# A change to a kernel

A Trainium2 kernel in raw Bass. Each change is traced through the code before it is run; then its result is given, and at the end why.

## The inputs

From the reference program:

~~~python
D_MODEL = 1024
BATCH = 1
SEQ = 256
DEPTH = 2
DEC_BATCH = 8
DEC_SEQ = 8
PAST_LEN = 1024
PAGE_SIZE = 128
BRANCH_W = 512
N_BRANCH = 4
A_HEADS = 4
A_DK = 128
A_DV = 128
B_HEADS = 8
B_Q_RANK = 384
B_KV_RANK = 256
B_NOPE = 64
B_ROPE = 32
B_VDIM = 64
C_CH = 512
C_WIDTH = 31
D_HEADS = 4
D_DK = 128
D_DV = 128
FFN_HIDDEN = -(-8 * D_MODEL // (3 * 256)) * 256
CHUNK = 128
Q_BLOCK = 128
ROPE_BASE = 10000.0
LN_EPS = 1e-5
RMS_EPS = 1e-6
DEEPNORM_ALPHA = (2 * DEPTH) ** 0.25
DEEPNORM_BETA = (8 * DEPTH) ** -0.25
CACHE_W = B_KV_RANK + B_ROPE
IN_SIZES = (A_HEADS * A_DK, A_HEADS * A_DK, A_HEADS * A_DV, A_HEADS * A_DV, A_HEADS, A_HEADS,
            B_Q_RANK, B_KV_RANK, B_ROPE,
            2 * C_CH,
            D_HEADS * D_DK, D_HEADS * D_DK, D_HEADS * D_DV, D_HEADS * D_DV,
            N_BRANCH * D_MODEL)
IN_OFFSETS = tuple(int(o) for o in np.cumsum(IN_SIZES)[:-1])
N_IN = int(sum(IN_SIZES))
A_F_OFFSET = IN_OFFSETS[4]
~~~

The reference program's inputs, by name, type and shape:

~~~text
x_prompt: float32 [1, 256, 1024]
x_sample: float32 [8, 8, 1024]
cache_mla: float32 [2, 80, 128, 288]
state_mlstm_C: float32 [2, 8, 4, 128, 128]
state_mlstm_n: float32 [2, 8, 4, 128]
state_mlstm_m: float32 [2, 8, 4]
state_conv: float32 [2, 8, 30, 512]
state_ret: float32 [2, 8, 4, 128, 128]
page_table: int32 [8, 8]
c_prompt: float32 [1, 1024]
c_sample: float32 [8, 1024]
w_ada: float32 [2, 1024, 6144]
b_ada: float32 [2, 6144]
w_in: float32 [2, 1024, 9896]
b_in: float32 [2, 9896]
mla_q_norm: float32 [2, 384]
mla_w_uq: float32 [2, 384, 768]
mla_kv_norm: float32 [2, 256]
mla_w_uk: float32 [2, 256, 8, 64]
mla_w_uv: float32 [2, 256, 8, 64]
conv_w: float32 [2, 31, 512]
conv_b: float32 [2, 512]
conv_ln_g: float32 [2, 512]
conv_ln_b: float32 [2, 512]
w_branch: float32 [2, 4, 512, 1024]
w_out: float32 [2, 1024, 1024]
ln1_g: float32 [2, 1024]
ln1_b: float32 [2, 1024]
w_ffn1: float32 [2, 1024, 2816]
w_ffn3: float32 [2, 1024, 2816]
w_ffn2: float32 [2, 2816, 1024]
ln2_g: float32 [2, 1024]
ln2_b: float32 [2, 1024]
~~~

## The kernel

This version passes the check below. Parts that the changes do not touch are left out, as marked.

~~~python
from contextlib import ExitStack
import numpy as np
import concourse.bass as bass
from concourse import mybir
from concourse.alu_op_type import AluOpType as ALU
F32 = mybir.dt.float32
F32R = mybir.dt.float32r
I32 = mybir.dt.int32
ACT = mybir.ActivationFunctionType
AX = mybir.AxisListType.X
P = 128
D_MODEL, SEQ, DEPTH, NB, TS, PAST, PAGE = 1024, 256, 2, 8, 8, 1024, 128
NS = NB * TS
T = SEQ + NS
KC = D_MODEL // P
H = 4
# ... lines 17 to 20 left out
FT = HID // P
# ... lines 22 to 24 left out
LN_EPS, RMS_EPS = 1e-5, 1e-6
QSCALE = P ** -0.5
BSCALE = (NOPE + ROPE) ** -0.5
NEG = -1.0e30
TOK = [(0, 128), (128, 128), (256, NS)]
W = 129
SAMP = slice(SEQ, T)
# ... lines 32 to 64 left out
BLOCKS += [("out", i) for i in range(4)] + FFN[:1] + [("ada", 20)] + FFN[1:2] + [("ada", 23)] + FFN[2:] + STAGED
# ... lines 66 to 72 stand in the diff
    for _b in BLOCKS[8:] if _l else BLOCKS:
        if (_l, _b) in ORDER or _b in STAGED:
            continue
        ORDER.append((_l, _b))
# ... lines 77 to 83 stand in the diff
TILES = (["small", "kv0", "kv1", "bq0", "bq1", "bq2"] + [f"{x}{i}" for x in ("aq", "ak", "av", "ao", "ca", "cg", "dq", "dk", "dv", "dg") for i in range(4)]
         + [f"g{n}_{i}" for n in range(4) for i in range(8)])
BIAS = {n: 48 + i for i, n in enumerate(TILES)}
SM = {}
# ... lines 88 to 91 left out
NSM = _at
# ... lines 93 to 153 left out
    c["eps"] = np.tile(np.array([[LN_EPS, RMS_EPS, 1.0, 0.0]], f), (P, 1))
# ... lines 155 to 167 left out
        self.waited, self.last = {}, {}
        self.layer = 0
    def sem(self, name):
        if name not in self.sems:
            self.sems[name] = self.ctx.enter_context(self.nc.semaphore(name))
        return self.sems[name]
    def ev(self, name, label, by=1, layer=None):
        key = name, self.layer if layer is None else layer, label
        self.total[name] = self.total.get(name, 0) + by
        assert key not in self.value, key
        self.value[key] = self.total[name]
        self.last[name.split("_")[0]] = (name, self.total[name])
        return self.sem(name), by
    def at(self, name, label, layer=None):
        return self.sem(name), self.known[name, self.layer if layer is None else layer, label] if self.known else 1
    def times(self, name, each, layer=None):
        return self.sem(name), each * ((self.layer if layer is None else layer) + 1)
def decoder_program(nc, a, known):
    ctx = ExitStack()
    with ctx:
        place = {}
# ... lines 189 to 193 left out
        C = Counts(nc, ctx, known)
        ev, at, times = C.ev, C.at, C.times
# ... lines 196 to 201 left out
        def cs(name):
            o, n = CAT[name]
            return const[:, o:o + n]
        ident, gather = cs("ident"), cs("gather")
        ones = cs("causal")[:, P:2 * P]
        smallw = sb("smallw", [P, NSM])
        def sw(name, i=0, n=1):
            o = (SM[name] if name in SM else BIAS[name]) + i
            return smallw[:, o:o + n]
        x = sb("x", [P, KC, T])
        u = sb("u", [P, KC, T])
        acc = sb("acc", [P, KC, T])
        ring = sb("ring", [P, RING, 2048])
# ... lines 215 to 217 left out
        mod = sb("mod", [P, 48, 9])
# ... lines 219 to 226 left out
        gt = sb("gt", [P, 4, T])
        tmp = sb("tmp", [P, 2, T])
        std = sb("std", [P, T])
        stats = sb("stats", [P, 128])
        pages = sb("pages", [1, NB * NPG], I32)
        wh = sb("wh", [P, 2, 1024], F32R)
# ... lines 233 to 245 left out
        vtok = part(3 * H * W, dict(n=3, h=H, d=W), "n h d")
# ... lines 247 to 251 left out
        qz = part(2 * 544, None, None)
        hh0 = used[0] - 2 * 512 - 2 * 544 - 3 * 512
        grow = part(6 * T, dict(r=6, t=T), "r t", start=hh0)[0:4]
        r4 = part(T, None, None, start=hh0 + 6 * T)
# ... lines 256 to 269 left out
        uhi, ulo = over("uhi", [P, KC, T], "u"), over("ulo", [P, KC, T], "x")
        wlx = over("wlx", [P, RING, 2048], "ring")
# ... lines 272 to 277 stand in the diff
        vlat = accf[:, 0:1024].rearrange("p (n f) -> p n f", n=2)
# ... lines 279 to 295 left out
        taps_ps = ctx.enter_context(nc.psum_tensor("taps_ps", [P, 512], F32))
# ... lines 297 to 301 left out
        def landed(eng, block, layer=None):
# ... lines 303 to 312 left out
        with nc.Block() as block:
            block_end = {}
            @block.tensor
            def _(pe):
# ... lines 317 to 331 left out
                def last_use(g, sem, name, layer=None):
                    block_end[g] = (sem, name, C.layer if layer is None else layer)
                for C.layer in range(DEPTH):
# ... lines 335 to 340 left out
                    def halves_tile(o, hi, q, n, name):
                        def low(k):
                            return nc.tensor.matmul(o, wlx[:, n % RING, k * P:(k + 1) * P], uhi[:, k, :], start=False, stop=False)
                        for first in (0, KC // 2):
                            half = range(first, first + KC // 2)
# ... lines 346 to 357 left out
                            if not first:
                                pe.wait_ge(*at("dve_u", "low"))
                                for k in half:
# ... lines 361 to 381 stand in the diff
                        low = wlx[:, n % RING, j * KC * P:(j + 1) * KC * P]
# ... lines 383 to 396 left out
                            nc.tensor.matmul(o, hi[:, k * P:(k + 1) * P], xl[:, k, :], start=False, stop=False).then_inc(*ev("pe_h", (q, j)))
                            nc.tensor.matmul(o, low[:, k * P:(k + 1) * P], xh[:, k, :], start=False, stop=True).then_inc(*ev("pe_z", name))
# ... lines 399 to 404 left out
                        for k in range(KC):
                            last = nc.tensor.matmul(o, low[:, k * P:(k + 1) * P], xh[:, k, :], start=False, stop=k == KC - 1)
                        last.then_inc(*ev("pe_z", name))
# ... lines 408 to 413 stand in the diff
                            else:
                                split_tile(q, n, j, name, free[j], uhi, ulo)
# ... lines 416 to 419 left out
                    def turn(p, layer=None):
                        layer = C.layer if layer is None else layer
                        turned[layer] = 2 * p + 2
                        pe.wait_ge(*at("act_mod", 2 * p + 1, layer))
                        ps = bank("m", ("adaT", p), ("dve_mod", ("sum", p)), layer)
                        for j in range(4):
                            last = nc.tensor.transpose(ps[:, j * P:(j + 1) * P], rowb[:, j // 2, j % 2 * P:(j % 2 + 1) * P], ident)
                        last.then_inc(*ev("pe_m", ("adaT", p), layer=layer))
                    def condition(i, layer):
                        if ("ada", i) in STAGED:
                            pe.wait_ge(*times("in_staged", 16 * len(STAGED), layer))
# ... lines 431 to 437 stand in the diff
                        last.then_inc(*ev("pe_z", ("ada", i), layer=layer))
                        if n is not None:
                            last_use(n, "pe_z", ("ada", i), layer)
                    def ada(a0, a1, through=True, layer=None):
                        layer = C.layer if layer is None else layer
                        for i in range(a0, a1):
                            condition(i, layer)
                            if i % 2 == 0 and turned[layer] < i:
                                turn(i // 2 - 1, layer)
                        if through:
                            turn(a1 // 2 - 1, layer)
# ... lines 449 to 456 left out
                    in_tiles(("small", "kv0"), [("dve_s", "kr"), ("act_b", ("sq", 0))], first=True)
# ... lines 458 to 620 left out
                            nc.tensor.transpose(ps[0:tn, 0:100], r4[0:100, t0:t0 + tn], ident[0:100, 0:100]).then_inc(*ev("pe_m", ("g4T", t)))
# ... lines 622 to 701 left out
                        nc.tensor.transpose(ps[0:NS, 0:NS], pb[0:NS, b % 2, 512:576], ident[0:NS, 0:NS]).then_inc(*ev("pe_m", ("snT", b)))
# ... lines 703 to 760 left out
                        def go():
                            if b >= 1:
                                sample_back(b - 1)
                            if b < NB:
                                sample_turn(b)
                            if b == CONV_NORM:
                                channel_sum("conv var", sqc, 4, ("act_cy", ("sq", 3)), ("act_cy", "std"))
                        return go
                    def at_the_end(b):
                        def go():
                            if b < NB:
                                sample_values(b)
                            else:
                                sample_out()
# ... lines 775 to 786 left out
                    def mean_part(which, k):
                        if k == 0:
                            bank("m", ("strips", which), ("act_n", ("strips", which)))
                        pe.wait_ge(*at("dve_r", ("r", which, k)))
                        g = 32 * (k % 4)
                        return nc.tensor.matmul(banks[C.layer, ("strips", which)][g:g + 32, 0:T], ones[:, 0:32], u[:, k, :], start=k < 4, stop=k >= 4)
                    def norm_mean(which, meanwhile=None):
                        for k in range(KC // 2, KC):
                            last = mean_part(which, k)
                        last.then_inc(*ev("pe_m", ("strips", which)))
                        if meanwhile:
# ... lines 798 to 814 stand in the diff
# ... lines 815 to 907 left out
                    def last_sums():
                        pe.wait_ge(*at("act_n", ("sqs", 2)))
                        ps = bank("m", ("var", 2), ("dve_r", ("xn", 2, KC - 1)))
                        nc.tensor.matmul(ps[:, 0:T], gather, std[:], start=True, stop=False)
                        pe.wait_ge(*at("dve_r", ("mu", 2, KC - 1)))
                        group("m", ("rest", 2), ("dve_r", ("mu all", 2)), [(ones, u[:, KC - 1, :])])
# ... lines 914 to 920 stand in the diff
                                pe.wait_ge(*at("dve_f", j))
                            if i % 16 == 0:
                                hi, lo = ffn_weights(FT + i // 16)
# ... lines 924 to 930 stand in the diff
                            elif i % 16 == 15:
                                last.then_inc(*ev("pe_z", ("ffn2", i // 16)))
# ... lines 933 to 946 stand in the diff
                    layer = C.layer if layer is None else layer
                    return a[name][(slice(layer, layer + 1),) + tuple(slice(None) for _ in range(len(a[name].shape) - 1))]
# ... lines 949 to 964 left out
                def load_small(layer):
                    sp.dma_start(smallw[:, 0:SM["ln2g"]], of(dram("small", layer), "p f")[:, 0:SM["ln2g"]]).then_inc(C.sem("in_small"), 16)
                def load_last_norm(layer):
                    sp.dma_start(smallw[:, SM["ln2g"]:], of(dram("small", layer), "p f")[:, SM["ln2g"]:]).then_inc(C.sem("in_ln2"), 16)
# ... lines 969 to 975 stand in the diff
# ... lines 976 to 1058 left out
                        sp.dma_start(x[:], a["o_y"] if C.layer else a["x"]).then_inc(C.sem("in_x"), 16)
# ... lines 1060 to 1067 left out
            def _(act):
                for C.layer in range(DEPTH):
                    def go(sem, label, out, in_, func, **kw):
                        in_turn(act, "act")
                        return nc.scalar.activation(out, in_, func, **kw).then_inc(*ev(sem, label))
# ... lines 1073 to 1075 left out
                    def m(name):
                        act.wait_ge(*at("pe_m", name))
                        return banks[C.layer, name]
# ... lines 1079 to 1088 left out
                    def high(q, halves=(0, 1), layer=None):
# ... lines 1090 to 1106 left out
                    if C.layer == 0:
                        act.wait_ge(pre["pre_c"], 16)
                        nc.scalar.activation(siluc[:, :, 0:9], mod[:, 0:KC, :], ACT.Silu).then_inc(pre["pre_act"], 1)
# ... lines 1110 to 1116 stand in the diff
                                if n // 4 == first // 4:
                                    act.wait_ge(*at("pe_z", ("ada", i)))
# ... lines 1119 to 1127 left out
                            for k in range(first, first + KC // 2):
                                prompt_high(k)
                                if k == first:
                                    act.wait_ge(*at("dve_u", ("s2", first)))
                                    go("act_uh", ("samples", first), uhi[:, first:first + KC // 2, SAMP], samples[:, first:first + KC // 2, :], ACT.Copy)
                        high(0, (1,))
# ... lines 1134 to 1143 stand in the diff
                    for i, name in enumerate(("kv0", "kv1", "bq0", "bq1", "bq2")):
# ... lines 1145 to 1147 left out
                        go("act_b", ("z", i), ckv[:, i, :] if i < 2 else bqz[:, i - 2, :], ps[:, 0:T], ACT.Identity, bias=sw(name))
                        go("act_b", ("sq", i), sq5[:, i, :], ps[:, 0:T], ACT.Square, bias=sw(name))
# ... lines 1150 to 1155 stand in the diff
                    for r in range(2):
                        go("act_q", ("qr", r), qr[:, r, :], z(("uq", 4 + r))[:, 0:T], ACT.Copy)
# ... lines 1158 to 1167 left out
                    def prompt_exp(h):
                        for i in range(2):
                            act.wait_ge(*at("dve_pa", ("nm", h, i)))
                            go("act_pa", ("e", h, i), pp[:, i, 0:(i + 1) * P], pp[:, i, 0:(i + 1) * P], ACT.Exp,
                               bias=stats[:, 4 + i:5 + i], scale=BSCALE, accum_out=stats[:, 8 + i:9 + i])
# ... lines 1173 to 1378 left out
                    def squares(which):
                        for k in range(KC):
                            act.wait_ge(*at("dve_r", ("mu", which, k)))
                            nc.scalar.activation(acc[:, k, :], u[:, k, :], ACT.Square).then_inc(*ev("act_n", ("sq", which, k)))
                        go("act_n", ("std", which), std[:], m(("var", which))[:, 0:T], ACT.Sqrt, bias=cs("eps")[:, 0:1], scale=1.0 / D_MODEL)
# ... lines 1384 to 1452 left out
                            ada(a_, a_ + 1, C.layer + 1)
# ... lines 1454 to 1480 stand in the diff
                    def V():
                        in_turn(dve, "dve")
                        return nc.vector
# ... lines 1484 to 1486 left out
                    def m(name):
                        dve.wait_ge(*at("pe_m", name))
                        return banks[C.layer, name]
# ... lines 1490 to 1501 left out
                    def modulate_halves():
                        def per_batch(v):
                            return v[:, :, 1:9].rearrange("p k (b t) -> p k b t", t=1).to_broadcast([P, KC // 2, NB, TS])
                        samples = taps_ps[:, :].rearrange("p (k t) -> p k t", k=KC)
                        for first in (0, KC // 2):
# ... lines 1507 to 1512 left out
                            V().tensor_scalar_add(sc, sc, 1.0).then_inc(*ev("dve_u", ("sc", first)))
                            dve.wait_ge(*at("dve_u", ("sc", first)))
                            dve.wait_ge(pre["pre_x"], 16)
                            ds = samples[:, half, :].rearrange("p k (b t) -> p k b t", b=NB)
                            V().tensor_tensor(ds, x[:, half, SAMP].rearrange("p k (b t) -> p k b t", b=NB), per_batch(sc), ALU.mult).then_inc(*ev("dve_u", ("s1", first)))
                            dve.wait_ge(*at("dve_u", ("s1", first)))
                            V().tensor_tensor(ds, ds, per_batch(sh), ALU.add).then_inc(*ev("dve_u", ("s2", first)))
                            if first:
                                dve.wait_ge(*at("act_hq", (0, 0)))
                                V().tensor_tensor(low_ring(SPLIT[0])[:, 0:512], ring_of(SPLIT[0])[:, 0:512], wh[:, 0, 0:512], ALU.subtract).then_inc(*ev("dve_u", "low"))
# ... lines 1523 to 1525 left out
                                V().tensor_scalar(held[k], x[:, k, 0:SEQ], mod[:, KC + k, 0:1], mod[:, k, 0:1], ALU.mult, ALU.add).then_inc(*ev("dve_u", ("p", k)))
                            dve.wait_ge(*at("act_uh", ("samples", first)))
                            V().tensor_tensor(ulo[:, half, SAMP], samples[:, half, :], uhi[:, half, SAMP], ALU.subtract).then_inc(*ev("dve_ul", ("samples", first)))
                            for k in mine:
                                dve.wait_ge(*at("act_uh", k))
# ... lines 1531 to 1553 stand in the diff
                    if C.layer == 0:
                        nc.vector.memset(siluc[:, :, 9:32], 0.0).then_inc(pre["pre_dve"], 1)
# ... lines 1556 to 1563 stand in the diff
                    V().tensor_scalar_add(grow[:, 0, :], ps[0:4, 0:T], sw("small")[0:4]).then_inc(*ev("dve_s", "i"))
                    V().tensor_scalar_add(grow[:, 5, :], ps[32:36, 0:T], sw("small")[32:36]).then_inc(*ev("dve_s", "f"))
                    V().tensor_scalar_add(krz[64:96, :], ps[64:96, 0:T], sw("small")[64:96]).then_inc(*ev("dve_s", "kr"))
# ... lines 1567 to 1652 left out
                            V().tensor_tensor(pp[:, i, 0:n], m(("ps", h, i))[:, 0:n], cs("negP")[:, 256 - n:256], ALU.add).then_inc(*ev("dve_pa", ("s", h, i)))
# ... lines 1654 to 1969 left out
                    for k in range(KC):
                        gated(1, k // 4 * 4, k % 4)
# ... lines 1972 to 1977 stand in the diff
                        mean = m(("mean", 2))
                        V().scalar_tensor_tensor(out=u[:, d, :], in0=mean[:, 0:T], scalar=part, in1=u[:, d, :], op0=ALU.mult, op1=ALU.add
                                               ).then_inc(*ev("dve_r", "ax centred"))
# ... lines 1981 to 1986 stand in the diff
                                        ALU.mult).then_inc(*ev("dve_r", ("g", 2, d)))
# ... lines 1988 to 1990 left out
                        nc.vector.tensor_tensor(u[:, d, SAMP], ps[:, SAMP], u[:, d, SAMP], ALU.add).then_inc(*ev("dve_r", ("mu", 2, d)))
                    def variance_late():
                        dve.wait_ge(*at("act_n", "rest squared"))
                        V().scalar_tensor_tensor(out=tmp[:, 1, :], in0=m(("var", 2))[:, 0:T], scalar=1.0 / D_MODEL, in1=gt[:, 1, :], op0=ALU.mult,
                                               op1=ALU.subtract).then_inc(*ev("dve_r", ("var", 2)))
                        rest = m(("rest", 2))
# ... lines 1997 to 2006 left out
                            nc.vector.tensor_scalar_mul(x[:, half, :], x[:, half, :], ALPHA).then_inc(*ev("dve_r", ("ax", half.start)))
# ... lines 2008 to 2017 left out
                            nc.vector.tensor_tensor(u[:, d, SAMP], ps[:, SAMP], x[:, d, SAMP], ALU.add).then_inc(*ev("dve_r", ("r", 1, d)))
                    def residual(which, name, g, src_x, split=None):
                        for d in range(KC):
                            if split:
# ... lines 2022 to 2028 stand in the diff
                            dve.wait_ge(*at("dve_mod", 11 if which == 1 else 23))
                            nc.vector.tensor_scalar_mul(ps[:, 0:SEQ], ps[:, 0:SEQ], mod[:, g + d, 0:1]).then_inc(*ev("dve_r", ("gp", which, d)))
# ... lines 2031 to 2039 left out
                    def centre(which):
                        ps = m(("mean", which))
                        for k in range(KC):
                            nc.vector.scalar_tensor_tensor(out=u[:, k, :], in0=ps[:, 0:T], scalar=-1.0 / D_MODEL, in1=u[:, k, :], op0=ALU.mult,
                                                   op1=ALU.add).then_inc(*ev("dve_r", ("mu", which, k)))
                    def deviation(which):
                        dve.wait_ge(*at("act_n", ("std", which)))
                        V().reciprocal(banks[C.layer, ("var", which)][:, 0:T], std[:]).then_inc(*ev("dve_r", ("rs", which)))
                        dve.wait_ge(*at("dve_r", ("rs", which)))
                        return banks[C.layer, ("var", which)][:, 0:T]
# ... lines 2050 to 2053 left out
                    def nine(name):
                        return sw(name, 0, KC).rearrange("p (k c) -> p k c", c=1).to_broadcast([P, KC, 9])
# ... lines 2056 to 2060 left out
                    V().tensor_tensor(sh, sh, shifted, ALU.add).then_inc(*ev("dve_u2", "sh"))
# ... lines 2062 to 2092 left out
                        V().tensor_tensor(ps[:, 0:T], ps[:, 0:T], std[:], ALU.mult).then_inc(*ev("dve_r", ("fr", name)))
                        nc.vector.tensor_copy(own, ps[:, T:T + 9]).then_inc(*ev("dve_r", ("fb", name)))
# ... lines 2095 to 2099 left out
                            nc.vector.tensor_tensor(x[:, k, :], u[:, k, :], rstd, ALU.mult).then_inc(*ev("dve_r", ("xn", 1, k)))
# ... lines 2101 to 2120 left out
                    V().tensor_tensor(ds, xs, sc_, ALU.mult).then_inc(*ev("dve_u2", "s1"))
                    dve.wait_ge(*at("dve_u2", "s1"))
                    V().tensor_tensor(ds, ds, sh_, ALU.add).then_inc(*ev("dve_u2", "s2"))
# ... lines 2124 to 2137 left out
                    for j in range(FOLDED, FT):
# ... lines 2139 to 2144 left out
                        elif j <= FOLDED + KC:
                            k = j - FOLDED - 1
                            if k >= KC // 2:
                                dve.wait_ge(*at("pool_x", k))
# ... lines 2149 to 2165 stand in the diff
                    def G():
                        in_turn(pool, "pool")
                        return nc.gpsimd
                    def low(q, halves=(0, 1)):
                        for i in halves:
                            pool.wait_ge(*at("act_hq", (q, i)))
                            half = slice(i * 1024, (i + 1) * 1024)
# ... lines 2173 to 2201 stand in the diff
                    for name in ("kv1", "bq1", "ao0"):
# ... lines 2203 to 2277 left out
                    for q in range(FFN_BLOCKS):
# ... lines 2279 to 2287 left out
                        if q == FOLDED + 1:
                            pool.wait_ge(*at("act_x", "samples"))
                            for k in range(KC // 2, KC):
                                G().tensor_tensor(xlo[:, k, :], acc[:, k, :], xhi[:, k, :], ALU.subtract).then_inc(*ev("pool_xl", k))
# ... lines 2292 to 2300 stand in the diff
            end = first
# ... lines 2302 to 2322 left out
    small = np.zeros((L, P, NSM), f)
# ... lines 2324 to 2382 left out
def kernel(**inputs):
# ... lines 2384 to 2396 left out
    L = DEPTH
# ... lines 2398 to 2408 left out
~~~

## The check

Each version is built for the chip and then run in the instruction-level simulator with its race detector on. The run must end, and the outputs must be finite and agree with the reference within bounds. A version can fail by a data race, a semaphore race, a deadlock, NaN or inf, wrong values, a read of memory that it has not written, or a refusal by the build. The simulator fills memory that was never written with NaN and refuses most reads of bytes that still belong to an earlier tile.

## Change 1, to the kernel above

~~~diff
--- before.py
+++ after.py
@@ -66,7 +66,7 @@
 NBLK = len(BLOCKS)
 SPLIT = [b for b in BLOCKS if b[0] in ("in", "out")]
 RING = 3
-ADA_BEHIND = {2 + a: a for a in range(6)}
+ADA_BEHIND = {2 + a: a for a in range(8)}
 ORDER = []
 for _l in range(DEPTH):
     _more = _l < DEPTH - 1
@@ -77,7 +77,7 @@
         if _more and _b[0] == "ffn2" and _b[1] - 1 in ADA_BEHIND:
             ORDER.append((_l + 1, ("ada", ADA_BEHIND[_b[1] - 1])))
     if _more:
-        ORDER += [(_l + 1, ("ada", 6)), (_l + 1, ("in", "small", "kv0")), (_l + 1, ("ada", 7))]
+        ORDER += [(_l + 1, ("in", "small", "kv0"))]
 PLACE = {b: g for g, b in enumerate(ORDER)}
 assert len(ORDER) == DEPTH * (NBLK - len(STAGED)) == len(PLACE)
 ARENA = 16512
@@ -272,6 +272,7 @@
         ghi, glo = over("ghi", [P, KC, T], "arena"), over("glo", [P, KC, T], "arena", KC * T)
         hhi, hlo = over("hhi", [P, FT, T], "arena"), over("hlo", [P, FT, T], "arena", FT * T)
         folded0 = (FT + FOLDED) * T
+        normed2, x1 = (nc.alloc_sbuf_tensor_at(n_, [P, KC, T], F32, offset=place["y"] + 4 * o_) for n_, o_ in (("normed2", 4096), ("x1", 0)))
         chi, clo = over("chi", [P, KC, WF], "arena", folded0), over("clo", [P, KC, WF], "arena", folded0 + KC * WF)
         staged = {b: arena[:, o:o + 2048] for b, o in zip(STAGED, (2 * KC * T, folded0 + 2 * KC * WF))}
         accf = acc[:].rearrange("p k t -> p (k t)")
@@ -361,21 +362,34 @@
                                     low(k)
                         last.then_inc(*ev("pe_z", name))
                     def opening_tile(q, n, name, freed_by):
-                        o, hi = bank("z", name, freed_by)[:, 0:T], wh[:, 0, :]
                         pe.wait_ge(*at("act_hq", (q, 0)))
-                        if C.layer == 0:
-                            return halves_tile(o, hi, q, n, name)
-                        pe.wait_ge(*at("act_uh", "samples"))
-                        pe.wait_ge(*at("pool_l", (q, 0)))
+                        halves_tile(bank("z", name, freed_by)[:, 0:T], wh[:, 0, :], q, n, name)
+                    def opening_pair(q, n, names, free):
+                        out = [bank("z", name, f)[:, 0:T] for name, f in zip(names, free)]
+                        def high(j, k, values, start=False):
+                            return nc.tensor.matmul(out[j], wh[:, j, k * P:(k + 1) * P], values[:, k, :], start=start, stop=False)
+                        def low(j, k, stop=False):
+                            return nc.tensor.matmul(out[j], wlx[:, n % RING, (j * KC + k) * P:(j * KC + k + 1) * P], uhi[:, k, :], start=False, stop=stop)
+                        for j in range(2):
+                            pe.wait_ge(*at("act_hq", (q, j)))
+                            pe.wait_ge(*at("pool_l", (q, j)))
                         for k in range(KC):
+                            if k % (KC // 2) == 0:
+                                pe.wait_ge(*at("act_uh", ("samples", k)))
                             pe.wait_ge(*at("act_uh", k))
-                            nc.tensor.matmul(o, hi[:, k * P:(k + 1) * P], uhi[:, k, :], start=k == 0, stop=False)
-                            nc.tensor.matmul(o, wlx[:, n % RING, k * P:(k + 1) * P], uhi[:, k, :], start=False, stop=False)
-                        pe.wait_ge(*at("dve_ul", "samples"))
+                            for j in range(2):
+                                high(j, k, uhi, k == 0)
+                                if k < KC - 1:
+                                    low(j, k)
                         for k in range(KC):
+                            if k % (KC // 2) == 0:
+                                pe.wait_ge(*at("dve_ul", ("samples", k)))
                             pe.wait_ge(*at("dve_ul" if k < KC // 2 else "pool_ul", k))
-                            last = nc.tensor.matmul(o, hi[:, k * P:(k + 1) * P], ulo[:, k, :], start=False, stop=k == KC - 1)
-                        last.then_inc(*ev("pe_z", name))
+                            for j in range(2):
+                                last = high(j, k, ulo)
+                        last.then_inc(*ev("pe_h", (q, 1)))
+                        for j in range(2):
+                            low(j, KC - 1, True).then_inc(*ev("pe_z", names[j]))
                     def split_tile(q, n, j, name, freed_by, xh, xl, ready=None):
                         o, hi = bank("z", name, freed_by)[:, 0:T], wh[:, j, :]
                         pe.wait_ge(*at("act_hq", (q, j)))
@@ -408,6 +422,10 @@
                     def in_tiles(names, free, first=False, fill=(None, None)):
                         q = SPLIT.index(("in",) + names)
                         n, _ = weights(("in",) + names)
+                        if first and C.layer:
+                            opening_pair(q, n, names, free)
+                            last_use(n, "pe_z", names[1])
+                            return
                         for j, name in enumerate(names):
                             if first and j == 0:
                                 opening_tile(q, n, name, free[j])
@@ -431,7 +449,7 @@
                             n, w = None, staged["ada", i]
                         else:
                             n, w = weights(("ada", i), layer)
-                        ps = bank("m" if layer and i < 6 or i >= 22 else "z", ("ada", i), ("act_mod", i), layer)
+                        ps = bank("m" if layer and i < 8 or i >= 22 else "z", ("ada", i), ("act_mod", i), layer)
                         for k in range(KC):
                             g = 32 * (k % 4)
                             last = nc.tensor.matmul(ps[g:g + 32, 0:256], siluc[:, k, :], w[:, k * 256:(k + 1) * 256], start=k < 4, stop=k >= 4)
@@ -798,17 +816,6 @@
                             meanwhile()
                         pe.wait_ge(*at("act_n", ("strips", which)))
                         group("m", ("mean", which), ("dve_r", ("mu", which, KC - 1)), [(gather, std[:])])
-                    def norm_sums(which):
-                        norm_mean(which)
-                        if C.layer + 1 < DEPTH:
-                            ada(6, 7, through=False, layer=C.layer + 1)
-                        ps = bank("m", ("var", which), ("dve_r", ("xn", which, KC - 1)))
-                        for k in range(KC):
-                            pe.wait_ge(*at("act_n", ("sq", which, k)))
-                            last = nc.tensor.matmul(ps[:, 0:T], ones, acc[:, k, :], start=k == 0, stop=k == KC - 1)
-                        last.then_inc(*ev("pe_m", ("var", which)))
-                        if C.layer + 1 < DEPTH:
-                            ada(7, 8, layer=C.layer + 1)
                     for i in range(4):
                         n, w = weights(("out", i))
                         q = SPLIT.index(("out", i))
@@ -914,7 +921,7 @@
                         pe.wait_ge(*at("act_n", ("sq", 2, KC - 1)))
                         nc.tensor.matmul(ps[:, 0:T], ones, acc[:, KC - 1, :], start=False, stop=True).then_inc(*ev("pe_m", ("var", 2)))
                     for d in range(KC):
-                        ps = bank("z", ("fo", d), ("dve_r", ("r" if d < KC - 1 or C.layer < DEPTH - 1 else "mu", 2, d)))
+                        ps = bank("z", ("fo", d), ("dve_r", ("r" if d < KC - 1 else "mu", 2, d)))
                         for j in range(FT):
                             i = d * FT + j
                             if d == 0:
@@ -924,7 +931,7 @@
                             if i % 16 == 8:
                                 pe.wait_ge(*at("pool_w", FT + i // 16))
                             last = three(ps[:, 0:T], hi, lo, i % 16, hhi[:, j, :], hlo[:, j, :], j == 0, j == FT - 1)
-                            if d == KC - 1 and C.layer == DEPTH - 1:
+                            if d == KC - 1:
                                 early_sums(j)
                             if j == FT - 1:
                                 last.then_inc(*ev("pe_z", ("fo", d)))
@@ -933,14 +940,9 @@
                             if i % 16 == 15 and i // 16 in ADA_BEHIND and C.layer + 1 < DEPTH:
                                 a_ = ADA_BEHIND[i // 16]
                                 ada(a_, a_ + 1, through=False, layer=C.layer + 1)
-                            if i // 16 == 8 and i % 16 == 15 and C.layer + 1 < DEPTH:
-                                turn(2, C.layer + 1)
-                    if C.layer == DEPTH - 1:
-                        last_sums()
-                    else:
-                        for k in range(KC // 2):
-                            mean_part(2, k)
-                        norm_sums(2)
+                            if i == 168 and C.layer + 1 < DEPTH:
+                                turn(3, C.layer + 1)
+                    last_sums()
             @block.sync
             def _(sp):
                 def dram(name, layer=None):
@@ -969,7 +971,7 @@
                 def store_y(layer):
                     for k in (0, KC // 2):
                         sp.wait_ge(*at("act_n", ("x", 2, k + KC // 2 - 1), layer))
-                        sp.dma_start(a["o_y"][:, k:k + KC // 2, :], x[:, k:k + KC // 2, :]).then_inc(C.sem("out_y"), 16)
+                        sp.dma_start(a["o_y"][:, k:k + KC // 2, :], (x if layer == DEPTH - 1 else x1)[:, k:k + KC // 2, :]).then_inc(C.sem("out_y"), 16)
                 def load_pages(b):
                     r = b % 2
                     pgs = [sp.value_load(pages[0:1, b * NPG + g:b * NPG + g + 1], min_val=0, max_val=POOL - 1) for g in range(NPG)]
@@ -1110,7 +1112,7 @@
                     act.wait_ge(*times("in_small", 16))
                     samples = taps_ps[:, :].rearrange("p (k t) -> p k t", k=KC)
                     def prompt_high(k):
-                        go("act_uh", k, uhi[:, k, 0:SEQ], x[:, k, 0:SEQ], ACT.Identity, bias=mod[:, k, 0:1], scale=mod[:, KC + k, 0:1])
+                        go("act_uh", k, uhi[:, k, 0:SEQ], (normed2 if C.layer else x)[:, k, 0:SEQ], ACT.Identity, bias=mod[:, k, 0:1], scale=mod[:, KC + k, 0:1])
                     if C.layer == 0:
                         for first in (0, KC // 2):
                             for n, i in enumerate(ADA_FIRST):
@@ -1134,10 +1136,15 @@
                     else:
                         act.wait_ge(*at("dve_u", "sc"))
                         for k in range(KC):
+                            act.wait_ge(*at("dve_r", ("xn", 2, k), C.layer - 1))
                             prompt_high(k)
-                            if k == 0:
-                                act.wait_ge(*at("dve_u", "s2"))
-                                go("act_uh", "samples", uhi[:, :, SAMP], samples, ACT.Copy)
+                            if k % (KC // 2) == KC // 2 - 1:
+                                first = k - KC // 2 + 1
+                                act.wait_ge(*at("dve_u", ("s2", first)))
+                                go("act_uh", ("samples", first), uhi[:, first:k + 1, SAMP], samples[:, first:k + 1, :], ACT.Copy)
+                        for k in range(KC):
+                            nc.scalar.activation(x1[:, k, :], normed2[:, k, :], ACT.Identity, bias=sw("ln2b", k), scale=sw("ln2g", k)
+                                                 ).then_inc(*ev("act_n", ("x", 2, k), layer=C.layer - 1))
                     act.wait_ge(pre["pre_const"], 16)
                     after("small", 0)
                     after("kv0", 1)
@@ -1150,6 +1157,8 @@
                     go("act_b", "std kv", std[:], m("rms_kv")[:, 0:T], ACT.Sqrt, bias=cs("eps")[:, 1:2], scale=1.0 / KVR)
                     go("act_b", "std bq", tmp[:, 0, :], m("rms_bq")[:, 0:T], ACT.Sqrt, bias=cs("eps")[:, 1:2], scale=1.0 / QR)
                     for h in (0, 1):
+                        if C.layer and h == 0:
+                            act.wait_ge(*times("out_y", 32, C.layer - 1))
                         go("act_a", ("ao", h), y[:, 0, h, :], z(f"ao{h}")[:, 0:T], ACT.Sigmoid, bias=sw(f"ao{h}"))
                     for j in range(4):
                         go("act_q", ("even", j), q96[0:64, 2 * j, :], z(("uq", j))[0:64, 0:T], ACT.Copy)
@@ -1454,27 +1463,25 @@
                     if C.layer + 1 < DEPTH:
                         high(0, layer=C.layer + 1)
                     go("act_n", "early", stats[:, 31:32], ones[:, 0:1], ACT.Sqrt)
+                    if C.layer + 1 < DEPTH:
+                        ada(7, 8, C.layer + 1)
                     mean_strips(2)
-                    if C.layer + 1 < DEPTH:
-                        ada(6, 7, C.layer + 1)
-                        squares(2)
-                        ada(7, 8, C.layer + 1)
-                    else:
-                        for k in range(KC - 1):
-                            act.wait_ge(*at("dve_r", ("mu", 2, k)))
-                            nc.scalar.activation(acc[:, k, :], u[:, k, :], ACT.Square).then_inc(*ev("act_n", ("sq", 2, k)))
-                        go("act_n", ("sqs", 2), std[:], m(("sqs", 2))[:, 0:T], ACT.Copy)
-                        act.wait_ge(*at("dve_r", ("mu", 2, KC - 1)))
-                        go("act_n", ("sq", 2, KC - 1), acc[:, KC - 1, :], u[:, KC - 1, :], ACT.Square)
-                        ps = m(("rest", 2))
-                        go("act_n", "rest", gt[:, 0, :], ps[:, 0:T], ACT.Copy, scale=-1.0 / D_MODEL)
-                        go("act_n", "rest squared", gt[:, 1, :], ps[:, 0:T], ACT.Square, scale=1.0 / D_MODEL)
-                        act.wait_ge(*at("dve_r", ("var", 2)))
-                        go("act_n", ("std", 2), std[:], tmp[:, 1, :], ACT.Sqrt, bias=cs("eps")[:, 0:1])
-                    act.wait_ge(*times("in_ln2", 16))
-                    for k in range(KC):
-                        act.wait_ge(*at("dve_r", ("xn", 2, k)))
-                        nc.scalar.activation(x[:, k, :], u[:, k, :], ACT.Identity, bias=sw("ln2b", k)).then_inc(*ev("act_n", ("x", 2, k)))
+                    for k in range(KC - 1):
+                        act.wait_ge(*at("dve_r", ("mu", 2, k)))
+                        nc.scalar.activation(acc[:, k, :], u[:, k, :], ACT.Square).then_inc(*ev("act_n", ("sq", 2, k)))
+                    go("act_n", ("sqs", 2), std[:], m(("sqs", 2))[:, 0:T], ACT.Copy)
+                    act.wait_ge(*at("dve_r", ("mu", 2, KC - 1)))
+                    go("act_n", ("sq", 2, KC - 1), acc[:, KC - 1, :], u[:, KC - 1, :], ACT.Square)
+                    ps = m(("rest", 2))
+                    go("act_n", "rest", gt[:, 0, :], ps[:, 0:T], ACT.Copy, scale=-1.0 / D_MODEL)
+                    go("act_n", "rest squared", gt[:, 1, :], ps[:, 0:T], ACT.Square, scale=1.0 / D_MODEL)
+                    act.wait_ge(*at("dve_r", ("var", 2)))
+                    go("act_n", ("std", 2), std[:], tmp[:, 1, :], ACT.Sqrt, bias=cs("eps")[:, 0:1])
+                    if C.layer == DEPTH - 1:
+                        act.wait_ge(*times("in_ln2", 16))
+                        for k in range(KC):
+                            act.wait_ge(*at("dve_r", ("xn", 2, k)))
+                            nc.scalar.activation(x[:, k, :], u[:, k, :], ACT.Identity, bias=sw("ln2b", k)).then_inc(*ev("act_n", ("x", 2, k)))
             @block.vector
             def _(dve):
                 for C.layer in range(DEPTH):
@@ -1531,23 +1538,29 @@
                                 V().tensor_tensor(ulo[:, k, 0:SEQ], held[k], uhi[:, k, 0:SEQ], ALU.subtract).then_inc(*ev("dve_ul", k))
                     def modulate():
                         sc, sh = mod[:, KC:2 * KC, :], mod[:, 0:KC, :]
-                        V().tensor_scalar_add(sc, sc, 1.0).then_inc(*ev("dve_u", "sc"))
-                        dve.wait_ge(*at("dve_u", "sc"))
-                        dve.wait_ge(*at("act_n", ("x", 2, KC - 1), C.layer - 1))
-                        def per_batch(v):
-                            return v[:, :, 1:9].rearrange("p k (b t) -> p k b t", t=1).to_broadcast([P, KC, NB, TS])
                         samples = taps_ps[:, :].rearrange("p (k t) -> p k t", k=KC)
-                        ds = samples.rearrange("p k (b t) -> p k b t", b=NB)
-                        V().tensor_tensor(ds, x[:, :, SAMP].rearrange("p k (b t) -> p k b t", b=NB), per_batch(sc), ALU.mult).then_inc(*ev("dve_u", "s1"))
-                        dve.wait_ge(*at("dve_u", "s1"))
-                        V().tensor_tensor(ds, ds, per_batch(sh), ALU.add).then_inc(*ev("dve_u", "s2"))
                         def prompt(k):
                             return mps[k][:, 0:SEQ]
+                        for first in (0, KC // 2):
+                            half = slice(first, first + KC // 2)
+                            def per_batch(v):
+                                return v[:, half, 1:9].rearrange("p k (b t) -> p k b t", t=1).to_broadcast([P, KC // 2, NB, TS])
+                            for k in range(first, first + KC // 2):
+                                scaled2(k)
+                            ds = samples[:, half, :].rearrange("p k (b t) -> p k b t", b=NB)
+                            dve.wait_ge(*at("dve_r", ("xn", 2, first + KC // 2 - 1), C.layer - 1))
+                            if first:
+                                dve.wait_ge(*at("act_uh", ("samples", 0)))
+                            V().tensor_tensor(ds, normed2[:, half, SAMP].rearrange("p k (b t) -> p k b t", b=NB), per_batch(sc), ALU.mult
+                                            ).then_inc(*ev("dve_u", ("s1", first)))
+                            dve.wait_ge(*at("dve_u", ("s1", first)))
+                            V().tensor_tensor(ds, ds, per_batch(sh), ALU.add).then_inc(*ev("dve_u", ("s2", first)))
                         for k in range(KC // 2):
-                            V().tensor_scalar(prompt(k), x[:, k, 0:SEQ], sc[:, k, 0:1], sh[:, k, 0:1], ALU.mult, ALU.add).then_inc(*ev("dve_u", ("p", k)))
-                        dve.wait_ge(*times("out_y", 32, C.layer - 1))
-                        dve.wait_ge(*at("act_uh", "samples"))
-                        V().tensor_tensor(ulo[:, :, SAMP], samples, uhi[:, :, SAMP], ALU.subtract).then_inc(*ev("dve_ul", "samples"))
+                            V().tensor_scalar(prompt(k), normed2[:, k, 0:SEQ], sc[:, k, 0:1], sh[:, k, 0:1], ALU.mult, ALU.add).then_inc(*ev("dve_u", ("p", k)))
+                        dve.wait_ge(*at("act_uh", ("samples", KC // 2)))
+                        for first in (0, KC // 2):
+                            half = slice(first, first + KC // 2)
+                            V().tensor_tensor(ulo[:, half, SAMP], samples[:, half, :], uhi[:, half, SAMP], ALU.subtract).then_inc(*ev("dve_ul", ("samples", first)))
                         for k in range(KC // 2):
                             dve.wait_ge(*at("act_uh", k))
                             V().tensor_tensor(ulo[:, k, 0:SEQ], prompt(k), uhi[:, k, 0:SEQ], ALU.subtract).then_inc(*ev("dve_ul", k))
@@ -1556,8 +1569,6 @@
                     if C.layer == 0:
                         modulate_halves()
                     else:
-                        ada(6, 8)
-                        dve.wait_ge(*at("dve_mod", 7))
                         modulate()
                     dve.wait_ge(pre["pre_const"], 16)
                     ps = z("small")
@@ -1972,6 +1983,19 @@
                         if k:
                             sum_low(k - 1)
                     sum_low(KC - 1)
+                    def next_modulation():
+                        def nine(name):
+                            return sw(name, 0, KC).rearrange("p (k c) -> p k c", c=1).to_broadcast([P, KC, 9])
+                        ada(6, 8, C.layer + 1)
+                        dve.wait_ge(*times("in_ln2", 16))
+                        dve.wait_ge(*at("dve_mod", 7, C.layer + 1))
+                        sc, sh = mod[:, KC:2 * KC, :], mod[:, 0:KC, :]
+                        shifted = tmp[:, 0, 0:9 * KC].rearrange("p (k c) -> p k c", k=KC)
+                        V().scalar_tensor_tensor(out=shifted, in0=sc, scalar=1.0, in1=nine("ln2b"), op0=ALU.add, op1=ALU.mult).then_inc(*ev("dve_u2", "next b"))
+                        dve.wait_ge(*at("dve_u2", "next b"))
+                        V().tensor_tensor(sh, sh, shifted, ALU.add).then_inc(*ev("dve_u2", "next sh"))
+                        V().scalar_tensor_tensor(out=sc, in0=sc, scalar=1.0, in1=nine("ln2g"), op0=ALU.add, op1=ALU.mult
+                                               ).then_inc(*ev("dve_u", "sc", layer=C.layer + 1))
                     def centre_early():
                         d, part = KC - 1, -1.0 / (D_MODEL - P)
                         V().tensor_scalar_mul(u[:, d, :], x[:, d, :], ALPHA).then_inc(*ev("dve_r", "ax"))
@@ -1981,6 +2005,8 @@
                         for k in range(d):
                             nc.vector.scalar_tensor_tensor(out=u[:, k, :], in0=mean[:, 0:T], scalar=part, in1=u[:, k, :], op0=ALU.mult,
                                                    op1=ALU.add).then_inc(*ev("dve_r", ("mu", 2, k)))
+                        if C.layer + 1 < DEPTH:
+                            next_modulation()
                         ps = z(("fo", d))
                         V().tensor_tensor(ps[:, SAMP].rearrange("p (b t) -> p b t", b=NB), ps[:, SAMP].rearrange("p (b t) -> p b t", b=NB),
                                         mod[:, 40 + d, 1:9].rearrange("p (b t) -> p b t", t=1).to_broadcast([P, NB, TS]),
@@ -2022,7 +2048,7 @@
                                 for q in range(FT + 1, FFN_BLOCKS):
                                     if max(0, (16 * (q - FT - 1)) // FT) == d:
                                         split(q)
-                            if which == 2 and d == KC - 1 and C.layer == DEPTH - 1:
+                            if which == 2 and d == KC - 1:
                                 centre_early()
                                 break
                             ps = z((name, d))
@@ -2149,17 +2175,18 @@
                             V().tensor_scalar(x[:, k, :], x[:, k, :], sw("ln1g", k), sw("ln1b", k), ALU.mult,
                                             ALU.add).then_inc(*ev("dve_r", ("x", 1, k)))
                     residual(2, "fo", 40, x, split)
-                    if C.layer < DEPTH - 1:
-                        centre(2)
-                        rstd = deviation(2)
-                    else:
-                        rstd = variance_late()
-                    dve.wait_ge(*times("in_ln2", 16))
-                    for k in range(KC):
-                        if C.layer == DEPTH - 1 and k >= 3:
-                            dve.wait_ge(*at("pool_mu", k))
-                        nc.vector.scalar_tensor_tensor(out=u[:, k, :], in0=u[:, k, :], scalar=sw("ln2g", k), in1=rstd, op0=ALU.mult,
-                                               op1=ALU.mult).then_inc(*ev("dve_r", ("xn", 2, k)))
+                    rstd = variance_late()
+                    def scaled2(k, rstd=rstd, layer=C.layer):
+                        if k >= 3:
+                            dve.wait_ge(*at("pool_mu", k, layer))
+                        nc.vector.tensor_tensor(normed2[:, k, :], u[:, k, :], rstd, ALU.mult).then_inc(*ev("dve_r", ("xn", 2, k), layer=layer))
+                    if C.layer == DEPTH - 1:
+                        dve.wait_ge(*times("in_ln2", 16))
+                        for k in range(KC):
+                            if k >= 3:
+                                dve.wait_ge(*at("pool_mu", k))
+                            nc.vector.scalar_tensor_tensor(out=u[:, k, :], in0=u[:, k, :], scalar=sw("ln2g", k), in1=rstd, op0=ALU.mult,
+                                                   op1=ALU.mult).then_inc(*ev("dve_r", ("xn", 2, k)))
             @block.gpsimd
             def _(pool):
                 for C.layer in range(DEPTH):
@@ -2173,29 +2200,30 @@
                             G().tensor_tensor(low_ring(SPLIT[q])[:, half], ring_of(SPLIT[q])[:, half], wh[:, i, :], ALU.subtract).then_inc(*ev("pool_l", (q, i)))
                     def low_of(name, *halves):
                         low([q for q, b in enumerate(SPLIT) if name in b[1:]][0], halves or (0, 1))
-                    if C.layer:
-                        low_of("small")
-                        pool.wait_ge(*at("pe_z", ("fo", KC - 1), C.layer - 1))
-                    G().memset(r4[:], 0.0).then_inc(*ev("pool_z", "r4"))
-                    G().memset(qz, 0.0).then_inc(*ev("pool_z", "qz"))
-                    G().memset(vtok[:, :, :, P:W], 1.0).then_inc(*ev("pool_z", "ones"))
+                    def clear():
+                        G().memset(r4[:], 0.0).then_inc(*ev("pool_z", "r4"))
+                        G().memset(qz, 0.0).then_inc(*ev("pool_z", "qz"))
+                        G().memset(vtok[:, :, :, P:W], 1.0).then_inc(*ev("pool_z", "ones"))
                     if C.layer == 0:
+                        clear()
                         pool.wait_ge(pre["pre_x"], 16)
                         pool.wait_ge(*at("dve_u", ("sc", KC // 2)))
                     else:
-                        pool.wait_ge(*at("act_n", ("x", 2, KC - 1), C.layer - 1))
                         pool.wait_ge(*at("dve_u", "sc"))
                     mine = range(KC // 2 if C.layer else KC - 2, KC)
                     for k in mine:
-                        G().tensor_scalar(acc[:, k, 0:SEQ], x[:, k, 0:SEQ], mod[:, KC + k, 0:1], mod[:, k, 0:1], ALU.mult, ALU.add).then_inc(*ev("pool_u", k))
-                    if C.layer:
-                        pool.wait_ge(*times("out_y", 32, C.layer - 1))
-                    else:
+                        if C.layer:
+                            pool.wait_ge(*at("dve_r", ("xn", 2, k), C.layer - 1))
+                        G().tensor_scalar(acc[:, k, 0:SEQ], (normed2 if C.layer else x)[:, k, 0:SEQ], mod[:, KC + k, 0:1], mod[:, k, 0:1], ALU.mult,
+                                        ALU.add).then_inc(*ev("pool_u", k))
+                    if C.layer == 0:
                         pool.wait_ge(*at("act_hq", (0, 0)))
                         G().tensor_tensor(low_ring(SPLIT[0])[:, 512:1024], ring_of(SPLIT[0])[:, 512:1024], wh[:, 0, 512:1024], ALU.subtract).then_inc(*ev("pool_l", (0, 0)))
                     for k in mine:
                         pool.wait_ge(*at("act_uh", k))
                         G().tensor_tensor(ulo[:, k, 0:SEQ], acc[:, k, 0:SEQ], uhi[:, k, 0:SEQ], ALU.subtract).then_inc(*ev("pool_ul", k))
+                    if C.layer:
+                        clear()
                     if C.layer == 0:
                         low_of("small", 1)
                         pool.wait_ge(pre["pre_const"], 16)
@@ -2292,9 +2320,16 @@
                         pool.wait_ge(*at("act_w", (q, 1)))
                         G().tensor_tensor(wlo[q % 2][:, 1024:2048], ring_of(FFN[q])[:, 1024:2048], whi[q % 2][:, 1024:2048],
                                         ALU.subtract).then_inc(*ev("pool_w", q))
-                pool.wait_ge(*at("act_n", "rest"))
-                for k in range(3, KC):
-                    nc.gpsimd.tensor_tensor(u[:, k, :], u[:, k, :], gt[:, 0, :], ALU.add).then_inc(*ev("pool_mu", k))
+                    if C.layer + 1 < DEPTH:
+                        g = PLACE[C.layer + 1, SPLIT[0]]
+                        for i in range(2):
+                            pool.wait_ge(*at("act_hq", (0, i), C.layer + 1))
+                            half = slice(i * 1024, (i + 1) * 1024)
+                            G().tensor_tensor(wlx[:, g % RING, half], ring[:, g % RING, half], wh[:, i, :], ALU.subtract
+                                            ).then_inc(*ev("pool_l", (0, i), layer=C.layer + 1))
+                    pool.wait_ge(*at("act_n", "rest"))
+                    for k in range(3, KC):
+                        nc.gpsimd.tensor_tensor(u[:, k, :], u[:, k, :], gt[:, 0, :], ALU.add).then_inc(*ev("pool_mu", k))
         nc.all_engine_barrier()
         numbers = sorted(s.num for s in C.sems.values())
         for first in (n for n in numbers if n - 1 not in numbers):
~~~

### Trace

**Step 1. The hunks in order.**
1. `ADA_BEHIND` takes keys 2..9.
2. `ORDER` keeps only `small/kv0` in its tail.
3. New SBUF names: `x1` at `y`+0 and `normed2` at `y`+4096 floats, 2560 floats each.
4. PE: `opening_pair` uses two z banks, `act_hq`, `pool_l`, `act_uh`, `dve_ul`, `pool_ul`, `pe_h`, `pe_z`.
5. `in_tiles` calls it in layer 1.
6. Ada 6 and 7 of layer 1 use m banks.
7. `norm_sums` is removed.
8. Bank `("fo",7)` is freed by `mu` in both layers.
9. `early_sums` runs in both layers.
10. `turn(3)` at i=168; `last_sums` always.
11. `store_y(0)` reads `x1`.
12. `prompt_high` reads `normed2`.
13. ACT: per-k `xn` waits, samples in halves, `x1` writes.
14. ACT: `out_y` wait before `ao0`.
15. ACT tail: `ada(7,8)`, late variance in both layers.
16. DVE `modulate` is rewritten (`taps_ps`, `mps`, `ulo`).
17. DVE `ada(6,8)` leaves layer 1.
18. and 19. `next_modulation` (`mod`, `tmp[:,0]`, `smallw`) and its call.
20. `centre_early` in both layers.
21. `scaled2`.
22. Pool: `clear()` moved, waits changed.
23. Pool tail: low half of `small/kv0`, `pool_mu` per layer.

**Step 2. Ring.** FFN_HIDDEN = 11·256 = 2816, so FT = 22, i runs 0..175 and ffn2 has blocks 0..10. Ada a follows ffn2 block a+3, so ada 7 follows block 10. Eight ada blocks plus `small` are placed, as before, and the assert holds. The tail reads ffn2 9, ada6, ffn2 10, ada7, small. With RING = 3, `small` takes the slot of ada6, which PE finishes at i=143. ACT's `high(0)` therefore waits on nothing that comes later on PE.

**Step 3. Turns.** After ada 4, `turned` = 4. Ada 6 sees 4 < 6 and issues `turn(2)`, which replaces the removed line. Ada 7 is odd and issues none. `turn(3)` at i=168 waits `act_mod` 7, produced by the added ACT `ada(7,8)`. Each `adaT` key arises once. The ACT loop ending at line 1453 is left out, so its coverage of a=6 and not a=7 cannot be read.

**Step 4. Deadlock at d=7?** Ada 7 is issued at i=159, which is j=5; `turn(3)` is at j=14. ACT runs `ada(7,8)` before `mean_strips(2)`. A cycle needs PE to wait for `act_n strips` before j=5, and `early_sums` is left out. On DVE, `mu` 0..6 precede `next_modulation`, so ACT's squares 0..6 do not hang on `adaT 3`. `z(("fo",7))` follows, and PE reaches it without `next_modulation`. The printed lines form no cycle.

**Step 5. Arithmetic.** The old value is (n·g+b)(1+sc)+sh. The new code sets `sh += (sc+1)·b`, then `sc = (sc+1)·g`, and applies both to `normed2` = u·rstd, which is the same value. `shifted` reads the old `sc`, and `wait_ge("next b")` plus `in_turn` hold back the in-place write. `x1` = n·g+b. All operands are SBUF with at most one PSUM input per VectorE instruction. Pool touches only `normed2`, `acc`, `mod`, `ring`, `wh`, which is legal.

**Step 6. `ln2g`/`ln2b`.** ACT lost its `in_ln2` wait for layer 0. DVE waits `in_ln2` in `next_modulation` before `("dve_u","sc")`, and ACT waits on that event, so the load has landed. The SP gate on `load_last_norm(1)` is left out. The event `("act_n",("x",2,k))` of layer 0 still marks the last reader.

**Step 7. `uhi` over `u`.** `prompt_high(k)` overwrites u[:,k,0:256] after `("xn",2,k)`, the last reader of that row. For k=3 and k=7 the samples copy waits `s2`, which follows `xn` 3 and `xn` 7. For k≥3 `scaled2` waits `pool_mu k`, so Pool's write to u[k] is complete first.

**Step 8. `ulo` over `x`.** The `out_y` waits leave DVE and Pool. Layer 0's store now reads `x1`, so it no longer reads `x`. The last printed reader of `x` is `centre_early`, upstream of every `xn`. Pool writes `ulo` 4..7 after `act_uh k`, which is downstream of `xn`.

**Step 9. `taps_ps`, one bank.** The Trainium skill, PSUM page, says two engines on one bank and quadrant collide even on disjoint columns. ACT reads half 0 after `s2 0`. DVE writes half 4 only after `act_uh ("samples",0)`. ACT reads half 4 after `s2 4`, and DVE's reads wait `("samples",4)`. The accesses alternate strictly.

**Step 10. `mps[0..3]`.** `prompt(k)` overwrites the m banks after all eight `scaled2` calls, through `V()`. ACT's last m reads are `rest` and `rest squared`, and `variance_late` waits for the latter. The writes land on idle banks.

**Step 11. `opening_pair`.** Each j has its own bank with `start` at k=0. Terms per bank: 8 hi·uhi, 7+1 lo·uhi, 8 hi·ulo, all 24. `wlx` column (j·8+k)·128 ends at 2048. The labels `("samples",0)` and `("samples",4)` exist on both semaphores. `pe_h (q,1)` sits on the last reader of `wh`. The Trainium skill, TensorE page, says matmuls complete in program order, so both halves of `wh` are free at that increment. `pool_l (0,i)` of layer 1 now comes from the Pool tail, after `act_hq (0,i)`.

**Step 12. `acc`.** Pool writes acc[k] after `xn k`. That depends on `rstd`, hence on the `var` matmul, the last printed reader of `acc`.

**Step 13. `x1` and `normed2`.** Floats 0..2560 and 4096..6656 are disjoint. `x1` is written in full before `store_y` (waits on `x` 3 and 7). `normed2[k]` is written before each read by ACT, Pool and DVE. The first printed `y` write, `ao0`, waits `out_y` ≥ 32. Does 6656 fit in `y`, or cover a live neighbour? The declaration of `y` is left out.

**Step 14. `clear()`.** The removed wait on `("fo",7)` is covered, since `clear()` now follows `xn` waits. The memsets no longer precede `pool_ul`, so DVE's `grow` writes after `z("small")` are unordered with them. Do they overlap? `used[0]` is the end of `qz`, so `hh0` lies 2560 floats below its start. `grow` spans 0..1920 and `r4` 1920..2240, so all three are disjoint. The next `G()` on Pool waits for the last memset. The writers of `r4`, `qz` and `vtok`, and the parts between `vtok` and `qz`, are left out.

**Step 15. Weighing.** No printed line yields a fault. Four points stay open in unprinted code: the extent of `y` under `normed2`, the users of `r4` and `qz` after the later `clear()`, the position of the strips wait in `early_sums`, and the ACT ada loop. The riskiest visible access is the shared `taps_ps` bank, closed by `dve.wait_ge(*at("act_uh", ("samples", 0)))`. The forecast is a pass, with a data race the likeliest alternative.

Verdict before the run: it passes the check (chance of passing: 50 in 100).

### Result

The version passed the check. It also gave the right result on a Trainium2 chip.

## Why change 1 passed

A near version failed with a data race:

~~~text
PsumBankConflict: PSUM bank conflict (core 0): DVE WRITE(taps_ps) and the earlier Activation READ(taps_ps) both use PSUM bank 7, partitions 0-31, and nothing orders them: the earlier instruction is Activation instruction #505 and engine DVE is only synchronized with Activation instructions through #500.
Prior Instruction I-15719 : ACT Activation wait:S[act_uh]>=14 out=[dt.float32r@uhi_55_set+256:[[2560, 128], [320, 4], [1, 64]]] in=[dt.float32@taps_ps_set:[[512, 128], [1, 256]], 0, 1, 0] func=ActivationFunctionType.Copy  update:S[act_uh]++1
[cut]
~~~

From that version to this one:

~~~diff
--- before.py
+++ after.py
@@ -1550,4 +1550,6 @@
                             ds = samples[:, half, :].rearrange("p k (b t) -> p k b t", b=NB)
                             dve.wait_ge(*at("dve_r", ("xn", 2, first + KC // 2 - 1), C.layer - 1))
+                            if first:
+                                dve.wait_ge(*at("act_uh", ("samples", 0)))
                             V().tensor_tensor(ds, normed2[:, half, SAMP].rearrange("p k (b t) -> p k b t", b=NB), per_batch(sc), ALU.mult
                                             ).then_inc(*ev("dve_u", ("s1", first)))
@@ -1556,7 +1558,7 @@
                         for k in range(KC // 2):
                             V().tensor_scalar(prompt(k), normed2[:, k, 0:SEQ], sc[:, k, 0:1], sh[:, k, 0:1], ALU.mult, ALU.add).then_inc(*ev("dve_u", ("p", k)))
+                        dve.wait_ge(*at("act_uh", ("samples", KC // 2)))
                         for first in (0, KC // 2):
                             half = slice(first, first + KC // 2)
-                            dve.wait_ge(*at("act_uh", ("samples", first)))
                             V().tensor_tensor(ulo[:, half, SAMP], samples[:, half, :], uhi[:, half, SAMP], ALU.subtract).then_inc(*ev("dve_ul", ("samples", first)))
                         for k in range(KC // 2):
~~~

The riskiest place is `taps_ps`, a [P, 512] F32 tensor that fills one PSUM bank. The change splits layer 1's samples work into halves, at columns 0..255 and 256..511, and ScalarE and VectorE take turns on them. The Trainium skill, PSUM page, gives the rule: two engines on one bank and quadrant collide even on disjoint columns. The message applies the same rule.

I-15719 reads 256 columns of `taps_ps` into `uhi` at offset 256, four rows of 64. It waits for `act_uh` ≥ 14, which is 10 events of layer 0 plus `prompt_high` 0..3. It is therefore the `("samples", 0)` copy of layer 1. The message does not name the VectorE write. It is likely the `("s1", 4)` product into the upper half.

In the near version VectorE waited only on Pool's `pool_mu` and its own events, `xn` among them, between `("s2", 0)` and that write. The added `dve.wait_ge(*at("act_uh", ("samples", 0)))` orders the write after the copy. The hoisted `dve.wait_ge(*at("act_uh", ("samples", KC // 2)))` keeps VectorE's read of half 0 away from ScalarE's read of half 4. The same page counts read against read as a collision. A version lacking only that wait was not run.

Before the change, layer 1's single copy waited on `s2` for the whole bank, and VectorE's later read waited on `("act_uh", "samples")`, so nothing overlapped.

The trace in hindsight. Step 9 decided it: it named the bank rule and both `act_uh` waits. Step 5 is false in "Pool touches only `normed2`, `acc`, `mod`, `ring`, `wh`". Pool also writes `wlx`, `ulo`, `u`, `r4`, `qz` and `vtok`, and reads `uhi` and `gt`. None of these is a PSUM tensor, so the finding stands. Step 13 is inexact in "`x1` is written in full before `store_y`": the first DMA starts after `x` 3, so each half is written before its own DMA, which is enough. The other numbers recount correctly. Left-out lines carried step 2 (ffn2 numbering), step 4 (what PE waits for in `early_sums`), steps 5 and 10 (`in_turn`) and step 14 (`used[0]` as the end of `qz`). The pass settles the four open doubts for the check: the extent of `y`, the later `clear()`, `early_sums` and the ScalarE ada loop.

To carry over. When work on one PSUM bank is split into column halves that ScalarE and VectorE pipeline, check that each access by one engine, reads included, waits for the other engine's previous access to the bank, not only to the same half.
